# A change to a kernel

A Trainium2 kernel in raw Bass. Each change is traced through the code before it is run; then its result is given, and at the end why.

## The inputs

From the reference program:

~~~python
D_MODEL = 1024
BATCH = 1
SEQ = 256
DEPTH = 2
N_MIXERS = 2
N_RWKV_LAYERS = (DEPTH + 1) // 2
N_DSA_LAYERS = DEPTH // 2
N_META = 16
D_FF = 2816
NORM_EPS = 1e-6
HEAD_DIM = 64
ROPE_DIM = HEAD_DIM // 4
ROPE_THETA = 500000.0
RWKV_HEADS = D_MODEL // HEAD_DIM
D_DECAY_LORA = 64
D_AAA_LORA = 64
D_GATE_LORA = 160
RWKV_LN_EPS = 64e-5
ATT_HEADS = D_MODEL // HEAD_DIM
ATT_KV_HEADS = 4
ATT_GROUP = ATT_HEADS // ATT_KV_HEADS
IDX_HEADS = 8
IDX_DIM = 64
TOPK_MAX = 256
Q_BLOCK = 128
ATT_Q_W = ATT_HEADS * HEAD_DIM
ATT_KV_W = ATT_KV_HEADS * HEAD_DIM
IDX_Q_W = IDX_HEADS * IDX_DIM
ATT_SPLITS = (ATT_Q_W, ATT_Q_W + ATT_KV_W, ATT_Q_W + 2 * ATT_KV_W,
              ATT_Q_W + 2 * ATT_KV_W + IDX_Q_W, ATT_Q_W + 2 * ATT_KV_W + IDX_Q_W + IDX_DIM)
ATT_IN_W = ATT_Q_W + 2 * ATT_KV_W + IDX_Q_W + IDX_DIM + IDX_HEADS
DEPTH_2 = 1
RET_HEADS = 4
RET_DV = D_MODEL // RET_HEADS
RET_DK = RET_DV // 2
RET_CHUNK = 128
SC_WIDTH = D_MODEL
CONV_WIDTH = 3
NSA_DH = 64
WINDOW = 512
def setup_inputs(seed=0):
    out = dict(first_inputs(seed))
    for name, value in second_inputs(seed + 1).items():
        if name != "x":
            out[name + "_2"] = value
    return out
def setup_inputs(seed=0):
    import zlib
    import numpy as np
    out = dict(_drawn_inputs(seed))
    spreads = {}
    factors = {'rk_w1': 2.879,
     'rk_w2': 3.019,
     'rk_k_k': 2.696,
     'at_q_g': 8.0,
     'at_k_g': 8.0,
     'attn_norm_w_2': 3.171,
     'ret_norm_w_2': 39.097,
     'nsa_cmp_pos_2': 200.0,
     'ffn_norm_w_2': 15.925,
     'final_norm_w_2': 20.354,
     'nsa_cmp_w1_2': 3.472,
     'nsa_cmp_w2_2': 3.124}
    for name, (base, spread) in spreads.items():
        noise = np.random.default_rng([zlib.crc32(name.encode()), seed]).standard_normal(out[name].shape)
        drawn = base * np.exp(spread * noise) if base else spread * noise
        out[name] = __import__('jax').numpy.asarray(drawn.astype(out[name].dtype))
    for name, factor in factors.items():
        out[name] = (out[name] * factor).astype(out[name].dtype)
    return out
~~~

## The kernel

This version passes the check below. Parts that the changes do not touch are left out, as marked.

~~~python
from contextlib import ExitStack
import numpy as np
import concourse.bass as bass
from concourse import mybir
# ... lines 5 to 10 stand in the diff
DT = D // P
SEQ = 256
N_META = 16
T = SEQ + N_META
CHUNKS = [(0, N_META), (N_META, P), (N_META + P, P)]
HD = 64
FF = 2816
FT = FF // P
# ... lines 19 to 24 stand in the diff
    ("ffn", DT, 2 * FT), ("ffn_out", FT, DT),
    ("rk_r", DT, 8), ("rk_k", DT, 8), ("rk_v", DT, 8), ("rk_w1", DT, 1), ("rk_w2", 1, 8),
    ("rk_a1", DT, 1), ("rk_a2", 1, 8), ("rk_g1", DT, 2), ("rk_g2", 2, 8), ("rk_o", DT, 8),
    ("ffn", DT, 2 * FT), ("ffn_out", FT, DT),
    ("ffn", DT, 2 * FT), ("ffn_out", FT, DT),
# ... lines 30 to 40 left out
    for name, kt, nt in STAGES:
# ... lines 42 to 46 left out
STARTS, N_SLOTS = stage_starts()
PARAMS = {}
# ... lines 49 to 54 left out
N_PARAM = sum(c for _, c in PARAMS.values())
CONSTS = {}
# ... lines 57 to 63 left out
N_CONST = sum(int(np.prod(s)) for _, s in CONSTS.values())
EPS_RMS, EPS_LNX, EPS_RET = range(3)
def constants():
# ... lines 67 to 71 left out
    for name, width, half in (("rope_swap", HD, 8), ("ret_swap", P, 64)):
        for base in range(0, P, width):
# ... lines 74 to 83 left out
    for t0, _ in CHUNKS:
# ... lines 85 to 94 left out
    for n, (t0, size) in enumerate(CHUNKS):
# ... lines 96 to 102 left out
    return np.concatenate([c[n].reshape(P, -1) for n in CONSTS], axis=1)
def retention_decay():
    gamma = np.log1p(-(2.0 ** (-5.0 - np.arange(4))))
    key = np.arange(P)[:, None, None] + np.arange(2)[None, :, None] * P
    rel = np.arange(SEQ)[None, None, :] - key
    out = [np.where(rel >= 0, np.exp(g * np.maximum(rel, 0)), 0) * P ** -0.5 for g in gamma]
# ... lines 109 to 133 stand in the diff
            v = con[:, at:at + int(np.prod(shape))]
            return v.rearrange("p (a b) -> p a b", a=shape[0]) if len(shape) == 2 else v
        def param(name, n=0):
            at = PARAMS[name][0] + 8 * n
            return par[:, at:at + 8]
# ... lines 139 to 144 left out
        def carve(owner, *shapes):
            at, views = 0, []
            for shape in shapes:
                n = int(np.prod(shape))
                v = owner[:, at:at + n]
                if len(shape) == 2:
                    v = v.rearrange("p (a b) -> p a b", a=shape[0])
                if len(shape) == 3:
                    v = v.rearrange("p (a b c) -> p a b c", a=shape[0], b=shape[1])
                if len(shape) == 4:
                    v = v.rearrange("p (a b c d) -> p a b c d", a=shape[0], b=shape[1], c=shape[2])
                views.append(v)
                at += n
            assert at <= owner.shape[1], at
# ... lines 159 to 165 stand in the diff
        rk_mid, rk_mid_exp, rk_end = carve(small, (3, 8), (3, 8), (3, 8))
        (rk_lora,) = carve(group, (4, T))
        (at_q, at_kg, at_vg, at_p, at_pt, at_vtm, at_gg, at_max, at_sum, at_inv, ns_blk) = carve(
            group, (2, T), (2, T), (6, HD), (4, T), (3, 4, P), (4, 256), (2, 12), (4,), (4,), (4,),
            (16, 4 * N_CMP))
        (ns_gate, ns_cmp_hid, ns_cmp_k, ns_cmp_v, ns_kc, ns_vc, ds_wi, ds_top) = carve(
# ... lines 172 to 187 left out
        block = ctx.enter_context(nc.Block())
        TB = slice(N_META, T)
        EMPTIED_BY = {"rk_o": "dve", "at_o": "dve", "mix_out": "dve", "ffn_out": "dve", "cmp_v2": "act"}
        tiles_before, act_before, dve_before, owners = [], [], [], []
        n_act = n_dve = 2
        for name, kt, nt in STAGES:
# ... lines 194 to 196 left out
            for i in range(nt):
# ... lines 198 to 201 left out
                if by == "act":
                    n_act += 1
                    owners.append(("act_emptied", n_act))
# ... lines 205 to 210 stand in the diff
            s = stage_number(name, nth)
            return tiles_before[s] + STAGES[s][2]
        @block.sync
        def _(sp):
            sp.dma_start(con[:, :], consts).then_inc(S["consts_loaded"], 16)
            sp.dma_start(par[:, :], params).then_inc(S["consts_loaded"], 16)
            sp.dma_start(X[:, :, :], x_in).then_inc(S["x_loaded"], 16)
            loaded = [S[f"slot{i}_loaded"] for i in range(RING)]
            def load(slot, number):
# ... lines 220 to 240 stand in the diff
                if j == 0:
                    value = 16 * (number // RING + 1)
                    pe.wait_ge(S[f"slot{slot}_loaded"], value if turn is None else turn * 16 + value)
                return wring[:, slot, j * P:(j + 1) * P]
            def out_tile(bank, pos, rhs, kt, turn=None, size=T, before_k=None):
                for k in range(kt):
                    w = weight_tile(pos + k, turn)
                    if before_k:
                        before_k(k)
                    mm = pe.matmul(ps[:, bank, 0:size], w, rhs(k), start=(k == 0), stop=(k == kt - 1))
                    if k == kt - 1:
                        mm.then_inc(S["linear_ready"], 1)
                    elif used_pending[0]:
                        mm.then_inc(S["slots_used"], 1)
                        used_pending[0] = False
                    if (pos + k) % PER == PER - 1:
                        assert not used_pending[0]
                        used_pending[0] = True
            def bank_free(tile):
# ... lines 260 to 265 stand in the diff
                for i in range(nt):
# ... lines 267 to 309 stand in the diff
                    mm = pe.matmul(ps[:, bank, 0:size], weights, source(i), start=True, stop=True)
                mm.then_inc(S[done], 1)
            def settle(C):
                if C < 32:
                    pe.sem_inc(S["few_rows_waited"], 1)
            def rk_chunk(g, c, t0, C, lv, lx):
                step = g * 3 + (c + 1)
# ... lines 317 to 327 left out
                pe.wait_ge(S["rk_y_copied"], step)
# ... lines 329 to 337 left out
                pe.wait_ge(S["rk_masked"], step)
                pe.wait_ge(S["rk_tm_copied"], step)
# ... lines 340 to 369 left out
                pe.wait_ge(S["rk_z_copied"], step)
# ... lines 371 to 376 left out
                pe.wait_ge(S["rk_sa_copied"], step)
# ... lines 378 to 392 left out
            def attend(g, pre, steps, o_bank):
                count, chunks = len(steps), steps[-1][1] + 1
                pe.wait_ge(S[pre + "_staged"], g + 1)
                settle(steps[0][3])
                for n, c, t0, C, _, keys, _, parts, first, last in steps:
# ... lines 398 to 403 left out
                    pe.wait_ge(S[pre + "_probs"], g * count + (n + 1))
# ... lines 405 to 410 left out
                    pe.wait_ge(S[pre + "_probs_copied"], g * count + (n + 1))
# ... lines 412 to 422 left out
            pe.sem_inc(S["act_emptied"], 2)
            pe.sem_inc(S["dve_emptied"], 2)
            pe.wait_ge(S["consts_loaded"], 32)
# ... lines 426 to 433 stand in the diff
                linear(name, lambda k, buf=buf: buf[:, k, :])
            pe.wait_ge(S["rk_mixed"], 32)
            linear("rk_w1", lambda k: T2[:, k, :])
            pe.wait_ge(S["act_emptied"], owners[tiles_done("rk_w1") - 1][1])
# ... lines 438 to 440 left out
            pe.wait_ge(S["act_emptied"], owners[tiles_done("rk_a1") - 1][1])
# ... lines 442 to 444 left out
            pe.wait_ge(S["act_emptied"], owners[tiles_done("rk_g1") - 1][1])
            linear("rk_g2", lambda k: rk_lora[:, 2 + k, :])
            pe.wait_ge(S["rk_kk_squared"], 1)
            pe.wait_ge(S["act_emptied"], owners[tiles_done("rk_g2") - 1][1])
# ... lines 449 to 457 left out
            per_tile(head_ones, lambda i: A[:, 24 + i, :], range(8), T, "rk_y_summed")
            pe.wait_ge(S["rk_y_squared"], 1)
            per_tile(head_ones, lambda i: T1[:, i, :], range(8), T, "rk_y_var")
# ... lines 461 to 473 stand in the diff
            pe.wait_ge(S["ds_rooted"], 1)
            per_tile(head_ones, lambda i: A[:, 28 + i, :], range(4), T, "ds_summed")
            pe.wait_ge(S["ds_normed"], 1)
            pe.wait_ge(S["ds_rooted"], 2)
            for i, first, count in ((0, 0, 8), (1, 8, 4), (2, 14, 5)):
# ... lines 479 to 498 left out
            with pe.Fori(0, 4) as g:
                attend(g, "ds", DSA_STEPS, lambda u: 7)
# ... lines 501 to 510 stand in the diff
            pe.wait_ge(S["ret_roped"], 1)
            for c in range(2):
# ... lines 513 to 549 left out
            pe.wait_ge(S["act_emptied"], owners[tiles_done("nsa_in") - 1][1])
# ... lines 551 to 558 left out
            pe.wait_ge(S["act_emptied"], owners[tiles_done("cmp_k1") - 1][1])
            linear("cmp_k2", lambda k: ns_cmp_hid[:, k, :], size=4 * N_CMP)
            pe.wait_ge(S["ns_blocks"], 2)
            pe.wait_ge(S["act_emptied"], owners[tiles_done("cmp_k2") - 1][1])
            linear("cmp_v1", lambda k: ns_blk[:, k, :], size=4 * N_CMP)
            pe.wait_ge(S["act_emptied"], owners[tiles_done("cmp_v1") - 1][1])
# ... lines 565 to 574 left out
            mm.then_inc(S["linear_ready"], 1)
            pe.wait_ge(S["act_emptied"], owners[tile][1])
            pe.wait_ge(S["ns_turned_copied"], 1)
            with pe.Fori(0, 4) as g:
                attend(g, "ns", NSA_STEPS, lambda u: 7 - u)
            pe.wait_ge(S["ns_o_copied"], 9)
            linear("nsa_out", lambda k: T1[:, k, TB], size=SEQ)
            linear("nsa_mg", lambda k: H[:, k, TB], size=SEQ)
# ... lines 583 to 590 stand in the diff
            def copy(o, i, scale=1.0):
                return act.activation(o, i, ACT.Copy, scale=scale)
            def linear(name, put, func=lambda i: ACT.Copy, bias=None, nth=0, size=T):
                s = stage_number(name, nth)
                for i in range(STAGES[s][2]):
                    tile = tiles_before[s] + i
                    act.wait_ge(S["linear_ready"], tile + 1)
                    kw = {} if bias is None else {"bias": bias[:, i:i + 1]}
                    act.activation(put(i), ps[:, tile % 4, 0:size], func(i), **kw).then_inc(S["act_emptied"], 1)
            def norm(n, size, tokens):
                if n:
# ... lines 602 to 633 stand in the diff
                copy(rk_tm[0:C, 0:4, :], ps[0:C, 0, :].rearrange("p (a t) -> p a t", a=4))
                copy(rk_tm[0:C, 4:6, :], ps[0:C, 1, 0:256].rearrange("p (a t) -> p a t", a=2)
                     ).then_inc(S["rk_tm_copied"], 1)
                for n in range(C.bit_length() - 1):
                    act.wait_ge(S["rk_xx_ready"], g * 18 + (lv + n + 1))
                    copy(rk_xt[0:C, :, 0:C], ps[0:C, 1, :].rearrange("p (a t) -> p a t", a=4)[:, :, 0:C]
                         ).then_inc(S["rk_xt_ready"], 1)
                act.wait_ge(S["rk_sa_ready"], step)
                copy(rk_sa[0:C, :, :], ps[0:C, 6, 0:256].rearrange("p (a t) -> p a t", a=4)
                     ).then_inc(S["rk_sa_copied"], 1)
                act.wait_ge(S["rk_y_ready"], step)
# ... lines 645 to 649 left out
            def attend(g, pre, steps, put):
                count = len(steps)
                chunks = steps[-1][1] + 1
                for n, c, t0, C, _, keys, _, parts, first, last in steps:
                    nk = keys.shape[1]
                    act.wait_ge(S[pre + "_max"], g * count + (n + 1))
# ... lines 656 to 659 left out
                    act.wait_ge(S[pre + "_turned_probs"], g * count + (n + 1))
# ... lines 661 to 667 left out
            full = slice(0, T)
# ... lines 669 to 682 left out
            act.activation(T1[:, :, :], T1[:, :, :], ACT.Sqrt).then_inc(S["rk_kk_rooted"], 1)
            act.wait_ge(S["rk_logs_ready"], 1)
            act.activation(T1[:, :, :], T1[:, :, :], ACT.Exp).then_inc(S["rk_exps_ready"], 1)
            act.activation(A[:, 24:32, :], T2[:, :, :], ACT.Exp).then_inc(S["rk_exps_ready"], 1)
            act.drain()
            act.activation(T2[:, :, :], T2[:, :, :], ACT.Exp, scale=-1.0).then_inc(S["rk_exps_ready"], 1)
            act.activation(rk_mid_exp[:, :, :], rk_mid[:, :, :], ACT.Exp).then_inc(S["rk_exps_ready"], 1)
            act.sem_inc(S["rk_y_copied"], 1)
            with act.Fori(0, 4) as g:
                for c, (t0, C) in enumerate(CHUNKS):
                    rk_chunk(g, c, t0, C, (0, 4, 11)[c])
            act.wait_ge(S["rk_y_var"], 1)
# ... lines 695 to 703 stand in the diff
                act.wait_ge(S["ds_summed"], n + 1)
                act.activation(A[:, first:first + count, :], ps[:, 0:count, 0:T], ACT.Sqrt, bias=eps(EPS_RMS),
                               scale=1.0 / HD).then_inc(S["ds_rooted"], 1)
            act.wait_ge(S["ds_turned"], 1)
            for c, (t0, C) in enumerate(CHUNKS):
# ... lines 709 to 712 left out
            for n in range(2):
# ... lines 714 to 716 left out
                act.activation(T0[:, :, :], ps[:, :, 0:T], ACT.Relu).then_inc(S["ds_relu"], 1)
            act.sem_inc(S["ds_o_copied"], 1)
            def put_ds(g, t0, C):
                return copy(T2[:, bass.ds(g * 2, 2), t0:t0 + C],
                            ps[:, 7, 0:256].rearrange("p (a t) -> p a t", a=2)[:, :, 0:C])
# ... lines 722 to 728 stand in the diff
            act.wait_ge(S["ret_v_turned"], 1)
            copy(ret_vt.rearrange("p c j v -> p (c j v)"), ps[:, 0:4, :].rearrange("p a b -> p (a b)")
                 ).then_inc(S["ret_v_copied"], 1)
            act.wait_ge(S["ret_o_ready"], 1)
            copy(A[:, 40:48, TB], ps[:, :, 0:SEQ]).then_inc(S["ret_o_copied"], 1)
# ... lines 734 to 753 left out
            act.wait_ge(S["linear_ready"], tile + 1)
            copy(ns_cmp_v[0:N_CMP, :, :], ps[0:N_CMP, tile % 4, 0:256].rearrange("p (a v) -> p a v", a=4)
                 ).then_inc(S["act_emptied"], 1)
            act.sem_inc(S["ns_o_copied"], 1)
            def put_ns(g, t0, C):
                copy(T1[:, bass.ds(g * 2, 1), t0:t0 + C], ps[:, 7:8, 0:C])
                return copy(T1[:, bass.ds(g * 2 + 1, 1), t0:t0 + C], ps[:, 6:7, P:P + C])
            with act.Fori(0, 4) as g:
                attend(g, "ns", NSA_STEPS, put_ns)
# ... lines 763 to 770 stand in the diff
                return dve.tensor_tensor(o, a, b, op)
            def stt(o, a, scalar, b, op0, op1):
                return dve.scalar_tensor_tensor(out=o, in0=a, scalar=scalar, in1=b, op0=op0, op1=op1)
            def tiles_of(v, n, size):
                return v.unsqueeze(2).to_broadcast([P, n, size])
            def tokens_of(v, n):
                return v.unsqueeze(1).to_broadcast([v.shape[0], n, v.shape[1]])
            def norm(n, size, tokens, gain, done="h_ready"):
# ... lines 779 to 802 stand in the diff
                            tap = lambda n: par[:, bass.ds(turn * 2 + (at + 44 * n + 22 * half + p), 1)]
                            src, dst = conv_in[:, p, half, :], conv_out[:, p, half, TB]
                            dve.wait_ge(S["act_emptied"], turn * 4 + (a + 2 * p + half + 1))
                            dve.tensor_scalar(dst, src[:, TB], tap(2), None, ALU.mult)
                            dve.drain()
                            stt(dst, src[:, N_META - 1:T - 1], tap(1), dst, ALU.mult, ALU.add)
                            dve.drain()
                            stt(dst, src[:, N_META - 2:T - 2], tap(0), dst, ALU.mult, ALU.add
# ... lines 811 to 818 stand in the diff
                    tile = tiles_before[s] + i
                    dve.wait_ge(S["linear_ready"], tile + 1)
                    stt(X[:, i, tokens], ps[:, tile % 4, 0:size], factor, X[:, i, tokens], ALU.mult, ALU.add
                        ).then_inc(S["dve_emptied"], 1)
                dve.drain()
                dve.sem_inc(S["x_updated"], 1)
            def rk_prepare():
# ... lines 826 to 830 left out
                for i, m in enumerate((0, 2, 3, 1, 4, 5)):
                    if i >= 2:
                        dve.wait_ge(S["linear_ready"], tiles_done(names[i - 2]))
# ... lines 834 to 837 left out
                dve.wait_ge(S["act_emptied"], owners[tiles_done("rk_g2") - 1][1])
                tt(T0[:, :, :], K, tiles_of(param("k_k"), DT, T), ALU.mult)
                dve.drain()
                tt(T1[:, :, :], T0[:, :, :], T0[:, :, :], ALU.mult).then_inc(S["rk_kk_squared"], 1)
                tt(T2[:, :, :], R, tiles_of(param("r_k"), DT, T), ALU.mult)
                dve.wait_ge(S["rk_kk_summed"], 1)
                dve.tensor_scalar(T1[:, :, :], ps[:, :, 0:T], 1e-24, None, ALU.max).then_inc(S["rk_kk_clamped"], 1)
# ... lines 845 to 853 left out
                tt(T1[:, :, :], T2[:, :, :], K, ALU.mult).then_inc(S["rk_bonus_in"], 1)
# ... lines 855 to 869 left out
                dve.sem_inc(S["rk_logs_ready"], 1)
# ... lines 871 to 883 left out
                dve.sem_inc(S["rk_prepared"], 1)
            def rk_chunk(g, c, t0, C, lv):
                step = g * 3 + (c + 1)
                nl = C.bit_length() - 1
                dve.wait_ge(S["rk_products_ready"], step)
# ... lines 889 to 901 left out
                dve.wait_ge(S["rk_z_ready"], step)
# ... lines 903 to 917 left out
            def rk_stage(g):
# ... lines 919 to 925 left out
                dve.sem_inc(S["rk_staged"], 1)
            def rk_finish():
# ... lines 928 to 931 left out
                tt(T1[:, :, :], Y, Y, ALU.mult).then_inc(S["rk_y_squared"], 1)
# ... lines 933 to 943 left out
                tt(T0[:, :, :], Y, A[:, 40:48, :], ALU.mult).then_inc(S["rk_out_ready"], 1)
            def rope(first, count, swapped):
# ... lines 946 to 949 left out
                tt(x, x, T0[:, 0:count, :], ALU.add).then_inc(S[swapped], 1)
            def attend(g, pre, steps, gates):
                count = len(steps)
                for n, c, t0, C, branch, keys, bias, parts, first, last in steps:
                    nk = keys.shape[1]
                    p = at_p[0:C, :, 0:nk]
                    dve.wait_ge(S[pre + "_logits"], g * count + (n + 1))
# ... lines 957 to 959 left out
                    dve.wait_ge(S[pre + "_exp"], g * count + (n + 1))
# ... lines 961 to 968 left out
            def ds_select(n):
# ... lines 970 to 990 left out
                dve.tensor_scalar(T1[:, c, :], b, -NEG, NEG, ALU.mult, ALU.add).then_inc(S["ds_selected"], 1)
            full = slice(0, T)
# ... lines 993 to 1011 left out
            dve.wait_ge(S["act_emptied"], owners[tiles_done("at_in") - 1][1])
# ... lines 1013 to 1027 left out
            with dve.Fori(0, 4) as g:
# ... lines 1029 to 1034 left out
                dve.sem_inc(S["ds_staged"], 1)
# ... lines 1036 to 1045 left out
            tt(A[:, 0:8, TB], A[:, 0:8, TB], T0[:, :, TB], ALU.add).then_inc(S["ret_roped"], 1)
# ... lines 1047 to 1051 left out
            pair = lambda v, j: v.rearrange("p (h j) t -> p h j t", j=2)[:, :, j, :]
# ... lines 1053 to 1056 left out
            tt(T0[:, :, TB], A[:, 40:48, TB], A[:, 40:48, TB], ALU.mult).then_inc(S["ret_squared"], 1)
# ... lines 1058 to 1068 left out
            dve.wait_ge(S["act_emptied"], owners[tiles_done("ret_mg") - 1][1])
            tt(T2[:, :, TB], A[:, 0:8, TB], A[:, 8:16, TB], ALU.mult).then_inc(S["merged"], 1)
            dve.wait_ge(S["act_emptied"], owners[tiles_done("sc_in") - 1][1])
# ... lines 1072 to 1083 left out
            tt(T0[:, :, TB], T0[:, :, TB], A[:, 0:8, TB], ALU.mult).then_inc(S["sc_y_ready"], 1)
            dve.wait_ge(S["act_emptied"], owners[tiles_done("sc_mg") - 1][1])
            tt(A[:, 24:32, TB], A[:, 24:32, TB], A[:, 32:40, TB], ALU.mult)
            dve.drain()
            tt(T2[:, :, TB], T2[:, :, TB], A[:, 24:32, TB], ALU.add).then_inc(S["merged"], 1)
            dve.wait_ge(S["act_emptied"], owners[tiles_done("nsa_in") - 1][1])
            for kv in range(2):
                if kv:
                    dve.wait_ge(S["linear_ready"], tiles_done("cmp_k1"))
# ... lines 1093 to 1107 left out
            dve.wait_ge(S["act_emptied"], owners[tiles_done("cmp_v2") - 1][1])
            dve.drain()
            with dve.Fori(0, 4) as g:
# ... lines 1111 to 1119 left out
                dve.sem_inc(S["ns_staged"], 1)
                attend(g, "ns", NSA_STEPS, True)
            dve.wait_ge(S["act_emptied"], owners[tiles_done("nsa_mg") - 1][1])
            tt(A[:, 0:8, TB], A[:, 0:8, TB], A[:, 8:16, TB], ALU.mult)
            dve.drain()
            tt(T2[:, :, TB], T2[:, :, TB], A[:, 0:8, TB], ALU.add).then_inc(S["merged"], 1)
# ... lines 1126 to 1130 left out
def weight_stream(inp):
    def tiles(w, interleave=False):
        k, n = w.shape
        kt, nt = -(-k // P), -(-n // P)
# ... lines 1135 to 1143 left out
    def ffn(i, j):
# ... lines 1145 to 1170 left out
    for start, (name, kt, nt), parts in zip(STARTS, STAGES, per_stage):
        assert sum(len(t) for t in parts) == kt * nt, name
# ... lines 1173 to 1187 left out
    for name, (_, n) in PARAMS.items():
        assert cols[name].shape[1] == n, name
    return np.concatenate([cols[n] for n in PARAMS], axis=1)
# ... lines 1191 to 1209 left out
~~~

## The check

Each version is built for the chip and then run in the instruction-level simulator with its race detector on. The run must end, and the outputs must be finite and agree with the reference within bounds. A version can fail by a data race, a semaphore race, a deadlock, NaN or inf, wrong values, a read of memory that it has not written, or a refusal by the build. The simulator fills memory that was never written with NaN and refuses most reads of bytes that still belong to an earlier tile.

## Change 1, to the kernel above

~~~diff
--- before.py
+++ after.py
@@ -5,6 +5,7 @@
 ALU = mybir.AluOpType
 ACT = mybir.ActivationFunctionType
 F32 = mybir.dt.float32
+F32R = mybir.dt.float32r
 AX_X = mybir.AxisListType.X
 P = 128
 D = 1024
@@ -19,6 +20,9 @@
 N_CMP = 15
 RING = 6
 PER = 16
+HALF = PER // 2
+SPLIT_RING = 4
+FFN_SLOTS = 3 * FT * DT // PER
 LEVELS = 7
 NEG = -1e30
 STAGES = [
@@ -109,25 +113,41 @@
     return np.stack(out, axis=1).astype(np.float32).reshape(P, -1)
 def build(nc, stream, x_in, params, consts, decay, out):
     with ExitStack() as ctx:
-        def sb(name, shape):
-            return ctx.enter_context(nc.sbuf_tensor(name, shape, F32))
         class Semaphores(dict):
             def __missing__(self, name):
                 self[name] = ctx.enter_context(nc.semaphore(name))
                 return self[name]
         S = Semaphores()
-        X = sb("X", [P, DT, T])
-        H = sb("H", [P, DT, T])
-        T0 = sb("T0", [P, DT, T])
-        T1 = sb("T1", [P, DT, T])
-        T2 = sb("T2", [P, DT, T])
-        A = sb("A", [P, 48, T])
-        wring = sb("wring", [P, RING, PER * P])
-        par = sb("par", [P, N_PARAM])
-        con = sb("con", [P, N_CONST])
-        rms = sb("rms", [P, 2, T])
-        group = sb("group", [P, 7744])
-        small = sb("small", [P, 704])
+        place = [-(-nc.sbuf_base // 32) * 32]
+        def at_next(name, shape, dtype=F32):
+            t = nc.alloc_sbuf_tensor_at(name, shape, dtype, offset=place[0])
+            place[0] += -(-int(np.prod(shape[1:])) * 4 // 32) * 32
+            return t
+        X = at_next("X", [P, DT, T])
+        wring = at_next("wring", [P, RING, PER * P])
+        par = at_next("par", [P, N_PARAM])
+        con = at_next("con", [P, N_CONST])
+        rms = at_next("rms", [P, 2, T])
+        small = at_next("small", [P, 704])
+        shared = place[0]
+        H = at_next("H", [P, DT, T])
+        T0 = at_next("T0", [P, DT, T])
+        T1 = at_next("T1", [P, DT, T])
+        T2 = at_next("T2", [P, DT, T])
+        A = at_next("A", [P, 48, T])
+        group = at_next("group", [P, 7744])
+        place[0] = shared
+        w_high = at_next("w_high", [P, SPLIT_RING, HALF * P], F32R)
+        w_low = at_next("w_low", [P, SPLIT_RING, HALF * P], F32R)
+        in_high = at_next("in_high", [P, DT, T], F32R)
+        in_low = at_next("in_low", [P, DT, T], F32R)
+        hid_high = at_next("hid_high", [P, FT, T], F32R)
+        hid_low = at_next("hid_low", [P, FT, T], F32R)
+        normed = at_next("normed", [P, DT, T])
+        silu_out = at_next("silu_out", [P, 2, T])
+        hidden = at_next("hidden", [P, 2, T])
+        conv_in = at_next("conv_in", [P, 2, 2, T])
+        conv_out = at_next("conv_out", [P, 2, 2, T])
         ps = ctx.enter_context(nc.psum_tensor("ps", [P, 8, 512], F32))
         def const(name):
             at, shape = CONSTS[name]
@@ -159,7 +179,6 @@
             return views
         ident, ones, head_ones = const("ident"), const("ones"), const("head_ones")
         rope_swap, ret_swap, level, tri = const("rope_swap"), const("ret_swap"), const("level"), const("tri")
-        silu_out, conv_in, conv_out = carve(group, (2, T), (2, 2, T), (2, 2, T))
         (rk_ar, rk_bkv, rk_tm, rk_lb, rk_lk, rk_x, rk_xt, rk_ym, rk_z, rk_sa, rk_s, rk_sc) = carve(
             group, (2, 2, T), (3, 2, T), (6, P), (4, 2, P), (4, 2, P), (4, P), (4, P), (4, P), (4, HD), (4, HD),
             (2, HD), (2, 2))
@@ -205,6 +224,10 @@
                 else:
                     n_dve += 1
                     owners.append(("dve_emptied", n_dve))
+        def slot_of_ffn(n):
+            return any(0 <= n - STARTS[i] // PER < FFN_SLOTS for i, st in enumerate(STAGES) if st[0] in ("ffn", "ffn2"))
+        FFN_STAGES = [i for i, st in enumerate(STAGES) if st[0] in ("ffn", "ffn2")]
+        FFN_NORMS = (0, 2, 3, 5, 7)
         def stage_number(name, nth=0):
             return [i for i, s in enumerate(STAGES) if s[0] == name][nth]
         def tiles_done(name, nth=0):
@@ -220,21 +243,36 @@
                 sp.dma_start(wring[:, slot, :], stream[number]).then_inc(loaded[slot], 16)
             for n in range(RING):
                 load(n, n)
-            rounds = N_SLOTS // RING
-            with sp.Fori(1, rounds) as r:
-                for n in range(RING):
-                    sp.wait_ge(S["slots_used"], r * RING + (n - RING + 2))
-                    sp.dma_start(wring[:, n, :], stream[bass.ds(r * RING + n, 1)].rearrange("a p n -> p (a n)")
-                                 ).then_inc(loaded[n], 16)
-            for number in range(rounds * RING, N_SLOTS):
-                sp.wait_ge(S["slots_used"], number - RING + 2)
-                load(number % RING, number)
+            runs = []
+            counts = {"slots_split": 0, "slots_used": 0}
+            for n in range(N_SLOTS - RING):
+                name = "slots_split" if slot_of_ffn(n) else "slots_used"
+                counts[name] += 1
+                if runs and runs[-1][2] == name:
+                    runs[-1][1] += 1
+                else:
+                    runs.append([n + RING, 1, name, counts[name]])
+            for first, count, name, value in runs:
+                whole = count // RING * RING
+                if whole > RING:
+                    with sp.Fori(0, count // RING) as r:
+                        for n in range(RING):
+                            slot = (first + n) % RING
+                            sp.wait_ge(S[name], r * RING + (value + n))
+                            sp.dma_start(wring[:, slot, :], stream[bass.ds(r * RING + (first + n), 1)].rearrange(
+                                "a p n -> p (a n)")).then_inc(loaded[slot], 16)
+                else:
+                    whole = 0
+                for n in range(whole, count):
+                    sp.wait_ge(S[name], value + n)
+                    load((first + n) % RING, first + n)
             sp.wait_ge(S["final_ready"], DT)
             sp.dma_start(out.rearrange("p (a t) -> p a t", a=DT), H[:, :, TB]).then_inc(S["out_stored"], 16)
             sp.wait_ge(S["out_stored"], 16)
         @block.tensor
         def _(pe):
-            used_pending = [True]
+            used_pending = [False]
+            half_pending = [True]
             def weight_tile(pos, turn=None):
                 number, j = divmod(pos, PER)
                 slot = number % RING
@@ -260,6 +298,25 @@
                 if tile >= 4:
                     name, value = owners[tile - 4]
                     pe.wait_ge(S[name], value)
+            def split_out_tile(f, bank, first, kt, high, low, turn=None, size=T, before_k=None):
+                for k in range(kt):
+                    half, j = divmod(2 * FFN_SLOTS * f * HALF + first + k, HALF)
+                    if j == 0:
+                        pe.wait_ge(S["w_split"], half + 1 if turn is None else turn * 2 * RING + (half + 1))
+                    w = slice(j * P, (j + 1) * P)
+                    wh, wl = w_high[:, half % SPLIT_RING, w], w_low[:, half % SPLIT_RING, w]
+                    if before_k:
+                        before_k(k)
+                    o = ps[:, bank, 0:size]
+                    mm = pe.matmul(o, wh, high(k), start=(k == 0), stop=False)
+                    if half_pending[0]:
+                        mm.then_inc(S["halves_used"], 1)
+                        half_pending[0] = False
+                    pe.matmul(o, wh, low(k), start=False, stop=False)
+                    mm = pe.matmul(o, wl, high(k), start=False, stop=(k == kt - 1))
+                    if j == HALF - 1:
+                        half_pending[0] = True
+                mm.then_inc(S["linear_ready"], 1)
             def linear(name, rhs, nth=0, size=T, before_k=None):
                 s = stage_number(name, nth)
                 _, kt, nt = STAGES[s]
@@ -267,43 +324,55 @@
                     tile = tiles_before[s] + i
                     bank_free(tile)
                     out_tile(tile % 4, STARTS[s] + i * kt, rhs, kt, None, size, before_k if i == 0 else None)
-            def feed_forward(s, norm, size, tokens):
+            def feed_forward(f, size=T, tokens=slice(0, T)):
+                s = FFN_STAGES[f]
                 base, a, d = tiles_before[s], act_before[s], dve_before[s]
                 conv = STAGES[s][0] == "ffn2"
                 for tile in range(base, base + 4):
                     if tile >= 4:
                         bank_free(tile)
-                pe.wait_ge(S["h_ready"], DT * (norm + 1))
                 def pair(turn, p):
                     for half in range(2):
                         if conv:
-                            value = a + 2 * (p - 2) + half + 1
-                            pe.wait_ge(S["act_emptied"], turn * 2 * RING + value if turn is not None else value)
+                            value, step, name = a + 2 * (p - 2) + half + 1, 2 * RING, "act_emptied"
                         elif half == 0:
-                            pe.wait_ge(S["act_emptied"], turn * RING + (a + p - 1) if turn is not None else a + p - 1)
+                            value, step, name = a + p - 1, RING, "act_emptied"
                         else:
-                            pe.wait_ge(S["dve_emptied"], turn * RING + (d + p - 1) if turn is not None else d + p - 1)
-                        out_tile((base + 2 * p + half) % 4, STARTS[s] + (2 * p + half) * DT,
-                                 lambda k: H[:, k, tokens], DT, turn, size)
-                if STARTS[s] and STARTS[s] > STARTS[s - 1] + STAGES[s - 1][1] * STAGES[s - 1][2]:
-                    assert not used_pending[0]
-                    used_pending[0] = True
-                assert used_pending[0]
-                turns = FT // RING
-                with pe.Fori(0, turns) as turn:
-                    for p in range(RING):
+                            value, step, name = d + p - 1, RING, "dve_emptied"
+                        pe.wait_ge(S[name], value if turn is None else turn * step + value)
+                        there = None
+                        if p == half == 0:
+                            there = lambda k: pe.wait_ge(S["in_split"], DT * f + k + 1)
+                        split_out_tile(f, (base + 2 * p + half) % 4, (2 * p + half) * DT, DT,
+                                       lambda k: in_high[:, k, tokens], lambda k: in_low[:, k, tokens],
+                                       turn, size, there)
+                assert half_pending[0]
+                alone = FT % RING
+                for p in range(alone):
+                    pair(None, p)
+                with pe.Fori(0, FT // RING) as turn:
+                    for p in range(alone, alone + RING):
                         pair(turn, p)
-                for p in range(turns * RING, FT):
-                    pair(None, p)
-                def hidden_there(k):
-                    if conv or k >= FT - 2:
-                        pe.wait_ge(S["hidden_ready"] if conv else S["dve_emptied"],
-                                   k + 3 if conv else d + k + 1)
-                return hidden_there
+                s += 1
+                for i in range(DT):
+                    tile = tiles_before[s] + i
+                    bank_free(tile)
+                    split_out_tile(f, tile % 4, 2 * FT * DT + i * FT, FT,
+                                   lambda k: hid_high[:, k, tokens], lambda k: hid_low[:, k, tokens], None, size,
+                                   (lambda k: pe.wait_ge(S["hidden_split"], FT * f + k + 1)) if i == 0 else None)
             def norm_sum(n, size, tokens):
+                if n in FFN_NORMS:
+                    s = FFN_STAGES[FFN_NORMS.index(n)]
+                    if s and STARTS[s] > STARTS[s - 1] + STAGES[s - 1][1] * STAGES[s - 1][2]:
+                        assert not used_pending[0]
+                        used_pending[0] = True
+                squares = normed if n in FFN_NORMS else T0
                 pe.wait_ge(S["squares_ready"], n + 1)
                 for k in range(DT):
-                    mm = pe.matmul(ps[:, 4, 0:size], ones, T0[:, k, tokens], start=(k == 0), stop=(k == DT - 1))
+                    mm = pe.matmul(ps[:, 4, 0:size], ones, squares[:, k, tokens], start=(k == 0), stop=(k == DT - 1))
+                    if k == 0 and used_pending[0] and n in FFN_NORMS:
+                        mm.then_inc(S["slots_used"], 1)
+                        used_pending[0] = False
                 mm.then_inc(S["square_sum_ready"], 1)
             def per_tile(weights, source, banks, size, done):
                 for i, bank in enumerate(banks):
@@ -426,8 +495,7 @@
             full = slice(0, T)
             pe_norm = lambda n: norm_sum(n, T, full)
             pe_norm(0)
-            there = feed_forward(0, 0, T, full)
-            linear("ffn_out", lambda k: A[:, k, :], 0, before_k=there)
+            feed_forward(0)
             pe_norm(1)
             for i, (name, buf) in enumerate((("rk_r", T0), ("rk_k", T2), ("rk_v", T0))):
                 pe.wait_ge(S["rk_mixed"], 8 * (i + 1))
@@ -461,13 +529,11 @@
             pe.wait_ge(S["rk_out_ready"], 1)
             linear("rk_o", lambda k: T0[:, k, :])
             pe_norm(2)
-            there = feed_forward(stage_number("ffn", 1), 2, T, full)
-            linear("ffn_out", lambda k: A[:, k, :], 1, before_k=there)
+            feed_forward(1)
             pe_norm(3)
-            there = feed_forward(stage_number("ffn", 2), 3, T, full)
-            linear("ffn_out", lambda k: A[:, k, :], 2, before_k=there)
+            feed_forward(2)
             pe_norm(4)
-            pe.wait_ge(S["h_ready"], DT * 5)
+            pe.wait_ge(S["h_ready"], DT * 2)
             linear("at_in", lambda k: H[:, k, :])
             pe.wait_ge(S["ds_squared"], 1)
             per_tile(head_ones, lambda i: A[:, 20 + i, :], range(8), T, "ds_summed")
@@ -501,10 +567,9 @@
             pe.wait_ge(S["ds_o_copied"], 13)
             linear("at_o", lambda k: T2[:, k, :])
             pe_norm(5)
-            there = feed_forward(stage_number("ffn", 3), 5, T, full)
-            linear("ffn_out", lambda k: A[:, k, :], 3, before_k=there)
+            feed_forward(3)
             norm_sum(6, SEQ, TB)
-            pe.wait_ge(S["h_ready"], DT * 7)
+            pe.wait_ge(S["h_ready"], DT * 3)
             linear("ret_in", lambda k: H[:, k, TB], size=SEQ)
             pe.wait_ge(S["act_emptied"], owners[tiles_done("ret_in") - 1][1])
             per_tile(ret_swap, lambda i: A[:, i, TB], range(8), SEQ, "ret_swapped")
@@ -583,8 +648,7 @@
             pe.wait_ge(S["merged"], 3)
             linear("mix_out", lambda k: T2[:, k, TB], size=SEQ)
             norm_sum(7, SEQ, TB)
-            there = feed_forward(stage_number("ffn2"), 7, SEQ, TB)
-            linear("ffn_out", lambda k: A[:, k, TB], 4, size=SEQ, before_k=there)
+            feed_forward(4, SEQ, TB)
             norm_sum(8, SEQ, TB)
         @block.scalar
         def _(act):
@@ -602,32 +666,59 @@
                     act.wait_ge(S["x_updated"], n)
                 else:
                     act.wait_ge(S["x_loaded"], 16)
-                act.activation(T0[:, :, tokens], X[:, :, tokens], ACT.Square).then_inc(S["squares_ready"], 1)
+                squares = normed if n in FFN_NORMS else T0
+                act.activation(squares[:, :, tokens], X[:, :, tokens], ACT.Square).then_inc(S["squares_ready"], 1)
                 act.wait_ge(S["square_sum_ready"], n + 1)
-                if n:
-                    act.wait_ge(S["h_ready"], DT * n)
                 act.activation(rms[:, 0, 0:size], ps[:, 4, 0:size], ACT.Sqrt, bias=eps(EPS_RMS), scale=1.0 / D
                                ).then_inc(S["rms_ready"], 1)
-            def feed_forward(s):
-                base, d = tiles_before[s], dve_before[s]
-                with act.Fori(0, FT // 2) as turn:
-                    for p in range(2):
-                        act.wait_ge(S["linear_ready"], turn * 4 + (base + 2 * p + 1))
-                        act.wait_ge(S["dve_emptied"], turn * 2 + (d + p - 1))
-                        act.activation(silu_out[:, p, :], ps[:, (base + 2 * p) % 4, 0:T], ACT.Silu
+            def high_parts(f, i, turn=None):
+                number = STARTS[FFN_STAGES[f]] // PER + i
+                slot, value = number % RING, 16 * (number // RING + 1)
+                act.wait_ge(S[f"slot{slot}_loaded"], value if turn is None else turn * 16 + value)
+                for h in range(2):
+                    half = 2 * (FFN_SLOTS * f + i) + h
+                    if half >= SPLIT_RING:
+                        value = half - SPLIT_RING + 2
+                        act.wait_ge(S["halves_used"], value if turn is None else turn * 2 * RING + value)
+                    copy(w_high[:, half % SPLIT_RING, :], wring[:, slot, h * HALF * P:(h + 1) * HALF * P]
+                         ).then_inc(S["w_high_ready"], 1)
+            def feed_forward(f, size=T, tokens=slice(0, T)):
+                s = FFN_STAGES[f]
+                base, a, d = tiles_before[s], act_before[s], dve_before[s]
+                conv = STAGES[s][0] == "ffn2"
+                high_parts(f, 0)
+                for k in range(DT):
+                    act.wait_ge(S["normed_ready"], DT * f + k + 1)
+                    copy(in_high[:, k, tokens], normed[:, k, tokens]).then_inc(S["in_high_ready"], 1)
+                high_parts(f, 1)
+                def pair(turn, p):
+                    after = lambda value, step: value if turn is None else turn * step + value
+                    if conv:
+                        act.wait_ge(S["conved"], after(2 * p + 2, 2 * RING))
+                        for half in range(2):
+                            act.wait_ge(S["linear_ready"], after(base + 2 * p + half + 1, 2 * RING))
+                            copy(conv_in[:, p % 2, half, TB], ps[:, (base + 2 * p + half) % 4, 0:SEQ]
+                                 ).then_inc(S["act_emptied"], 1)
+                        high_parts(f, p + 2, turn)
+                        act.wait_ge(S["conved"], after(2 * p + 5, 2 * RING))
+                        if turn is not None or p >= 2:
+                            act.wait_ge(S["hidden_split"], after(FT * f + p - 1, RING))
+                        act.activation(silu_out[:, p % 2, TB], conv_out[:, p % 2, 0, TB], ACT.Silu
+                                       ).then_inc(S["silu_ready"], 1)
+                    else:
+                        act.wait_ge(S["linear_ready"], after(base + 2 * p + 1, 2 * RING))
+                        act.wait_ge(S["dve_emptied"], after(d + p - 1, RING))
+                        act.activation(silu_out[:, p % 2, :], ps[:, (base + 2 * p) % 4, 0:T], ACT.Silu
                                        ).then_inc(S["act_emptied"], 1)
-            def conv_feed_forward(s):
-                base = tiles_before[s]
-                with act.Fori(0, FT // 2) as turn:
-                    for p in range(2):
-                        act.wait_ge(S["conved"], turn * 4 + (2 * p + 2))
-                        for half in range(2):
-                            act.wait_ge(S["linear_ready"], turn * 4 + (base + 2 * p + half + 1))
-                            copy(conv_in[:, p, half, TB], ps[:, (base + 2 * p + half) % 4, 0:SEQ]
-                                 ).then_inc(S["act_emptied"], 1)
-                        act.wait_ge(S["conved"], turn * 4 + (2 * p + 5))
-                        act.wait_ge(S["hidden_ready"], turn * 2 + (p + 1))
-                        act.activation(silu_out[:, p, TB], conv_out[:, p, 0, TB], ACT.Silu).then_inc(S["silu_ready"], 1)
+                        high_parts(f, p + 2, turn)
+                alone = FT % RING
+                for p in range(alone):
+                    pair(None, p)
+                with act.Fori(0, FT // RING) as turn:
+                    for p in range(alone, alone + RING):
+                        pair(turn, p)
+                for i in range(FT + 2, FFN_SLOTS):
+                    high_parts(f, i)
             def rk_chunk(g, c, t0, C, lv):
                 step = g * 3 + (c + 1)
                 act.wait_ge(S["rk_turned"], step)
@@ -695,9 +786,9 @@
             act.activation(T1[:, :, :], ps[:, :, 0:T], ACT.Sqrt, bias=eps(EPS_LNX), scale=1.0 / HD
                            ).then_inc(S["rk_y_rooted"], 1)
             norm(2, T, full)
-            feed_forward(stage_number("ffn", 1))
+            feed_forward(1)
             norm(3, T, full)
-            feed_forward(stage_number("ffn", 2))
+            feed_forward(2)
             norm(4, T, full)
             linear("at_in", lambda i: A[:, i, :])
             for n, (first, count) in enumerate(((20, 8), (28, 4))):
@@ -722,7 +813,7 @@
             with act.Fori(0, 4) as g:
                 attend(g, "ds", DSA_STEPS, put_ds)
             norm(5, T, full)
-            feed_forward(stage_number("ffn", 3))
+            feed_forward(3)
             norm(6, SEQ, TB)
             act.dma_start(ret_decay, decay).then_inc(S["decay_loaded"], 16)
             linear("ret_in", lambda i: A[:, i, TB], lambda i: ACT.Silu if i >= 16 else ACT.Copy, size=SEQ)
@@ -763,8 +854,26 @@
             linear("nsa_out", lambda i: A[:, i, TB], size=SEQ)
             linear("nsa_mg", lambda i: A[:, 8 + i, TB], lambda i: ACT.Sigmoid, size=SEQ)
             norm(7, SEQ, TB)
-            conv_feed_forward(stage_number("ffn2"))
+            feed_forward(4, SEQ, TB)
             norm(8, SEQ, TB)
+        @block.gpsimd
+        def _(pool):
+            def low_parts(f, i, turn=None):
+                slot = (STARTS[FFN_STAGES[f]] // PER + i) % RING
+                for h in range(2):
+                    half = 2 * (FFN_SLOTS * f + i) + h
+                    pool.wait_ge(S["w_high_ready"], half + 1 if turn is None else turn * 2 * RING + (half + 1))
+                    pool.tensor_tensor(w_low[:, half % SPLIT_RING, :], wring[:, slot, h * HALF * P:(h + 1) * HALF * P],
+                                       w_high[:, half % SPLIT_RING, :].bitcast(F32), ALU.subtract
+                                       ).then_inc(S["w_split"], 1)
+                pool.drain()
+                pool.sem_inc(S["slots_split"], 1)
+            for f in range(len(FFN_STAGES)):
+                with pool.Fori(0, FFN_SLOTS // RING) as turn:
+                    for i in range(RING):
+                        low_parts(f, i, turn)
+                for i in range(FFN_SLOTS // RING * RING, FFN_SLOTS):
+                    low_parts(f, i)
         @block.vector
         def _(dve):
             def tt(o, a, b, op):
@@ -779,24 +888,42 @@
                 dve.wait_ge(S["rms_ready"], n + 1)
                 dve.reciprocal(rms[:, 1, 0:size], rms[:, 0, 0:size])
                 dve.drain()
-                for k in range(DT):
-                    stt(H[:, k, tokens], X[:, k, tokens], gain[:, k:k + 1], rms[:, 1, 0:size], ALU.mult, ALU.mult
-                        ).then_inc(S[done], 1)
+                if n not in FFN_NORMS:
+                    for k in range(DT):
+                        stt(H[:, k, tokens], X[:, k, tokens], gain[:, k:k + 1], rms[:, 1, 0:size], ALU.mult, ALU.mult
+                            ).then_inc(S[done], 1)
+                    return
+                f = FFN_NORMS.index(n)
+                for k in range(DT + 1):
+                    if k < DT:
+                        stt(normed[:, k, tokens], X[:, k, tokens], gain[:, k:k + 1], rms[:, 1, 0:size],
+                            ALU.mult, ALU.mult).then_inc(S["normed_ready"], 1)
+                    if k:
+                        dve.wait_ge(S["in_high_ready"], DT * f + k)
+                        tt(in_low[:, k - 1, tokens], normed[:, k - 1, tokens], in_high[:, k - 1, tokens].bitcast(F32),
+                           ALU.subtract).then_inc(S["in_split"], 1)
+            def split_hidden(turn, p, tokens):
+                tile = bass.ds(turn * 2 + p, 1)
+                dve.drain()
+                dve.tensor_copy(hid_high[:, tile, tokens], hidden[:, p:p + 1, tokens])
+                dve.drain()
+                tt(hid_low[:, tile, tokens], hidden[:, p:p + 1, tokens], hid_high[:, tile, tokens].bitcast(F32),
+                   ALU.subtract).then_inc(S["hidden_split"], 1)
             def feed_forward(s):
                 base, a = tiles_before[s], act_before[s]
                 with dve.Fori(0, FT // 2) as turn:
                     for p in range(2):
                         dve.wait_ge(S["linear_ready"], turn * 4 + (base + 2 * p + 2))
                         dve.wait_ge(S["act_emptied"], turn * 2 + (a + p + 1))
-                        tt(A[:, bass.ds(turn * 2 + p, 1), :], ps[:, (base + 2 * p + 1) % 4:(base + 2 * p + 1) % 4 + 1, 0:T],
-                           silu_out[:, p:p + 1, :], ALU.mult).then_inc(S["dve_emptied"], 1)
+                        tt(hidden[:, p, :], ps[:, (base + 2 * p + 1) % 4, 0:T], silu_out[:, p, :], ALU.mult
+                           ).then_inc(S["dve_emptied"], 1)
+                        split_hidden(turn, p, slice(0, T))
             def conv_feed_forward(s):
                 a = act_before[s]
                 at = PARAMS["ffn_conv"][0]
                 dve.memset(conv_in[:, :, :, N_META - 2:N_META], 0.0)
                 dve.drain()
                 dve.sem_inc(S["conved"], 4)
-                dve.sem_inc(S["hidden_ready"], 2)
                 with dve.Fori(0, FT // 2) as turn:
                     for p in range(2):
                         for half in range(2):
@@ -811,8 +938,8 @@
                                 ).then_inc(S["conved"], 1)
                         dve.drain()
                         dve.wait_ge(S["silu_ready"], turn * 2 + (p + 1))
-                        tt(A[:, bass.ds(turn * 2 + p, 1), TB], silu_out[:, p:p + 1, TB], conv_out[:, p:p + 1, 1, TB],
-                           ALU.mult).then_inc(S["hidden_ready"], 1)
+                        tt(hidden[:, p, TB], silu_out[:, p, TB], conv_out[:, p, 1, TB], ALU.mult)
+                        split_hidden(turn, p, TB)
             def residual(name, nth=0, size=T, tokens=slice(0, T), factor=1.0):
                 s = stage_number(name, nth)
                 for i in range(DT):
~~~

### Trace

1. Hunks in order.
 - Constants: `F32R`, `HALF` = 8, `SPLIT_RING` = 4, `FFN_SLOTS` = 3·22·8/16 = 33.
 - Buffers: fixed offsets; `H, T0, T1, T2, A, group` now share bytes with `w_high … conv_out`.
 - Helpers: `slot_of_ffn`, `FFN_STAGES`, `FFN_NORMS`.
 - SP: loads wait on `slots_used` or `slots_split`.
 - PE: `split_out_tile` (three F32R products per weight tile), `halves_used`, new `feed_forward`, `norm_sum` from `normed`, `h_ready` renumbered.
 - ACT: `high_parts`, new `feed_forward`; the `h_ready` wait in `norm` goes.
 - GpSimd: `low_parts` writes `w_low`, increments `w_split` and `slots_split`.
 - DVE: `normed`, `in_low`, `hidden`, `hid_high`, `hid_low`; `hidden_ready` goes.

2. Layout from `shared`, in bytes. First view: `H` 0–8704, `T0` –17408, `T1` –26112, `T2` –34816, `A` –87040, `group` –118016. Second view: `w_high` 0–16384, `w_low` –32768, `in_high` –41472, `in_low` –50176, `hid_high` –74112, `hid_low` –98048, `normed` –106752, `silu_out` –108928, `hidden` –111104, `conv_in` –115456, `conv_out` –119808. Growth is 1792 bytes; `N_PARAM` and `N_CONST` are formed in omitted lines, so the total cannot be formed.

3. Entering an FFN: can `normed` overwrite `group`, or `w_high` overwrite `T0`, while a reader is active? ACT `norm(n)` first waits `act.wait_ge(S["x_updated"], n)`. DVE increments that after `dve.drain()`, having waited `linear_ready` of the preceding output projection, which is the last PE reader of `T0` or `T2`. PE matmuls complete in program order by the Trainium skill's TensorE page, so earlier reads of `H`, `A`, `group` are done as well. `w_low` is written only after `w_high_ready`, behind the same wait. Closed.

4. Leaving an FFN: norm 1 writes `T0` and `H` over `w_high`. ACT again waits `x_updated`, which follows the last `linear_ready`; the PE needed every `w_split`, so GpSimd has finished its reads of `w_high` and writes of `w_low`. DVE writes `H` after `rms_ready`. Closed. Whether an omitted line expects a value in `T1` or upper `A` to survive an FFN is not printed.

5. Half counting. `first` = (2p+half)·8, so each first-part tile is one half, index 66f+2p+half. The output part begins at tile 352 = half 44, and 528/8 = 66 ends exactly. `halves_used` rises on the first matmul of each half, since `half_pending = [True]` at start and is set again at `j == HALF - 1`. Value h+2 therefore means half h has completed. ACT waits `half - SPLIT_RING + 2`: exactly the old occupant. For f=1, halves 66 and 67 wait 64 and 65, half 68 waits 66: all reached by FFN 0. Half 69 waits 67, the first matmul of half 66.

6. Is that last wait a cycle? Half 66 needs `w_split` 67 (from `high_parts(f, 0)`) and `in_split` 9. ACT copies all `in_high` before `high_parts(f, 1)`, and DVE writes `normed` k before waiting for `in_high_ready` k−1's count. The PE can start, so no cycle.

7. Pair p in ACT: after Silu, `high_parts(f, p + 2)` waits up to relative count 2p+3, the first matmul of half 2p+2, in pair p+1. That tile needs `act_emptied` a+p, given by Silu of pair p−1, and slot p+1's split, issued earlier. It proceeds. Pair 21 issues slot 23; `range(FT + 2, FFN_SLOTS)` gives 24–32. These need `ffn_out` progress, hence `hidden_split`, which DVE produces without further ACT work after the last Silu. No deadlock.

8. Loop steps. `alone` = 22 % 6 = 4, then three turns with p = 4..9. A turn moves 6 slots, 12 halves and 12 tiles; 12 % 4 = 0, so banks and half buffers are static. Waits use `turn * 2 * RING` for halves and `linear_ready`, `turn * RING` for emptied counts, `turn * 16` for slot loads. Last trip p = 9, turn 2: half 18+24 = 42, pair 21, right. GpSimd: five turns of 6 slots, then 30..32, also right.

9. Weight ring. Load n+6 waits for slot n's own semaphore with cumulative `counts`. An FFN slot is released after GpSimd reads both halves, drains and increments; ACT's read came before through `w_high_ready`. Ordinary slots: `used_pending` starts False, so the k-th completed slot gives k, matching a wait of `value + n` with no former +2. A padded last slot before FFN is set pending in `norm_sum` and counted on its first matmul; FFN 2 directly follows FFN 1 and adds none. After an FFN nothing is pending. A run of 33 uses `Fori(0, 5)` plus three static loads; slot and `stream` index agree.

10. Does GpSimd read `wring` without waiting for the DMA? ACT waits `slot…_loaded`, then its copy increments `w_high_ready`, on which GpSimd waits. Ordered. Operands are all SBUF, as GpSimd requires, and its partitions are its cores' own.

11. Input split. PE reads squares from `normed` before `square_sum_ready`; DVE rewrites it after `rms_ready`. `in_low` k−1 reads after `in_high_ready` DT·f+k. PE pair 0 waits `in_split` for each k, and pair 0 is always in the static part.

12. Hidden split. `hidden[:, p]` is drained before `tensor_copy`, and `hid_high` drained before the subtraction, as the VectorE page's warning on same-engine reads after writes demands. `hidden_split` totals 22 per FFN; the first output tile waits FT·f+k+1 for every k. `silu_out` reuse waits `dve_emptied` d+p−1, the multiply of pair p−2.

13. Convolution FFN. Before refilling `conv_in[p%2]`, count 4+2(p−2)+2 = 2p+2; first result 2p+5. `silu_out` reuse waits `hidden_split` FT·f+p−1, pair p−2. Only TB is written and only `tokens` = TB is read, plus the memset history columns. Closed.

14. `h_ready`: norms 1, 4, 6 now give 8, 16, 24; PE waits DT·2 and DT·3. The removed ACT wait guarded `rms[:, 0]`, now covered by `x_updated`, since DVE's reciprocal precedes the residual.

15. PSUM and operands: banks 0–3 for tiles, 4 for norms; one start and one stop per group. Both matmul operands are F32R, N is 272 or 256, output fp32. Every F32R buffer is written under that dtype. Dropping low×low leaves a far smaller error than either kept cross term. How the builder judges F32R on GpSimd output, the Trainium skill does not say.

16. Weighing: no printed fault found. The riskiest access is ACT's write of `w_high` over `H`, `T0` and old halves, closed by `x_updated` and the `halves_used` wait. Remaining doubt is in unseen lines, total space, and F32R acceptance and rounding. A pass is forecast.

Verdict before the run: it passes the check (chance of passing: 79 in 100).

### Result

The version passed the check.

## Why change 1 passed

A near version failed with a semaphore race:

~~~text
SemaphoreRace: PE (I-1352) increments semaphore 108:slots_used from 34 to 35 and is not ordered after SP (I-13110)'s wait for it >= 34, which can be met by Pool (I-11243) (incremented it to 34) and also by this update: on hardware the wait may pass after either.
~~~

From that version to this one:

~~~diff
--- before.py
+++ after.py
@@ -225,4 +225,6 @@
                     n_dve += 1
                     owners.append(("dve_emptied", n_dve))
+        def slot_of_ffn(n):
+            return any(0 <= n - STARTS[i] // PER < FFN_SLOTS for i, st in enumerate(STAGES) if st[0] in ("ffn", "ffn2"))
         FFN_STAGES = [i for i, st in enumerate(STAGES) if st[0] in ("ffn", "ffn2")]
         FFN_NORMS = (0, 2, 3, 5, 7)
@@ -242,13 +244,27 @@
             for n in range(RING):
                 load(n, n)
-            rounds = N_SLOTS // RING
-            with sp.Fori(1, rounds) as r:
-                for n in range(RING):
-                    sp.wait_ge(S["slots_used"], r * RING + (n - RING + 2))
-                    sp.dma_start(wring[:, n, :], stream[bass.ds(r * RING + n, 1)].rearrange("a p n -> p (a n)")
-                                 ).then_inc(loaded[n], 16)
-            for number in range(rounds * RING, N_SLOTS):
-                sp.wait_ge(S["slots_used"], number - RING + 2)
-                load(number % RING, number)
+            runs = []
+            counts = {"slots_split": 0, "slots_used": 0}
+            for n in range(N_SLOTS - RING):
+                name = "slots_split" if slot_of_ffn(n) else "slots_used"
+                counts[name] += 1
+                if runs and runs[-1][2] == name:
+                    runs[-1][1] += 1
+                else:
+                    runs.append([n + RING, 1, name, counts[name]])
+            for first, count, name, value in runs:
+                whole = count // RING * RING
+                if whole > RING:
+                    with sp.Fori(0, count // RING) as r:
+                        for n in range(RING):
+                            slot = (first + n) % RING
+                            sp.wait_ge(S[name], r * RING + (value + n))
+                            sp.dma_start(wring[:, slot, :], stream[bass.ds(r * RING + (first + n), 1)].rearrange(
+                                "a p n -> p (a n)")).then_inc(loaded[slot], 16)
+                else:
+                    whole = 0
+                for n in range(whole, count):
+                    sp.wait_ge(S[name], value + n)
+                    load((first + n) % RING, first + n)
             sp.wait_ge(S["final_ready"], DT)
             sp.dma_start(out.rearrange("p (a t) -> p a t", a=DT), H[:, :, TB]).then_inc(S["out_stored"], 16)
@@ -256,5 +272,5 @@
         @block.tensor
         def _(pe):
-            used_pending = [True]
+            used_pending = [False]
             half_pending = [True]
             def weight_tile(pos, turn=None):
@@ -852,5 +868,5 @@
                                        ).then_inc(S["w_split"], 1)
                 pool.drain()
-                pool.sem_inc(S["slots_used"], 1)
+                pool.sem_inc(S["slots_split"], 1)
             for f in range(len(FFN_STAGES)):
                 with pool.Fori(0, FFN_SLOTS // RING) as turn:
~~~

The easiest place to break was the release of weight-ring slots, because two engines now release them. GpSimd releases FFN slots after `pool.drain()`, and the PE releases all others.

In the near version both incremented `slots_used`. The message shows Pool (I-11243) taking it to 34 and PE (I-1352) from 34 to 35, while SP (I-13110) waits for `>= 34`. The PE's increment could also meet that wait, so the wait did not tell GpSimd's release of slot 32 from the PE's. The rule behind the message: where one engine's increment is to meet a wait, another engine's increment that could also meet it must be ordered after that wait or after the increments that the wait counted.

This version gives each releaser its own semaphore: `pool.sem_inc(S["slots_split"], 1)` on GpSimd and `mm.then_inc(S["slots_used"], 1)` on the PE. SP picks by the old slot's owner, `name = "slots_split" if slot_of_ffn(n) else "slots_used"`, with a count per name. FFN 0 has slots 0 to 32, so Pool's 33 increments go to `slots_split`. The first PE release then makes `slots_used` 1, not 34 or 35, and `used_pending = [False]` drops the old head start that the former `+ 2` wait allowed for. Each semaphore now rises from one engine in its own order.

On a chip. No chip run of this version is shown, and a pass in the simulator leaves that open.

The trace in hindsight. The forecast was right. Step 9 decided it: it matched each load to the old slot's own semaphore and cumulative count, though it did not name the two-releaser race that the split removes.

Step 7 is false at pair 21, where half 2p+2 is not "in pair p+1". Output tiles start at half 44, and slot 23's second half, 47, waits for the first use of half 44 inside pair 21's `high_parts`, so slot 23 needs `ffn_out` progress as slots 24–32 do. Its "after Silu" is also false for the convolution FFN, where `high_parts(f, p + 2, turn)` stands before the Silu. No cycle follows in either form, because the first matmul of half 44 waits only for `hidden_split` FT·f+1, which pair 0 gives, and for splits, copies and, in the plain form, a Silu issued earlier. Step 8's `turn * RING` for emptied counts does not hold in the convolution FFN either, where the PE's step for `act_emptied` is `2 * RING`.

The pass settles, for the simulator, the doubts on total space, F32R acceptance and rounding, and values kept across an FFN. Steps 2, 4 and 15 left those to omitted lines or builder behaviour.

To carry over. When a change lets a second engine release slots of a shared ring, check that no semaphore wait can be met by either engine's unordered increment; here a semaphore per releasing engine, with loads counted per name, keeps each wait unambiguous.
